# A change to a kernel

A Trainium2 kernel in raw Bass. Each change is traced through the code before it is run; then its result is given, and at the end why.

## The inputs

From the reference program:

~~~python
D_MODEL = 1024
BATCH = 1
SEQ = 512
DEPTH = 1
GRID_W = 64
PLE_DIM = 256
ATT_HEADS = 8
ATT_KV_HEADS = 2
HEAD_DIM = 128
Q_BLOCK = 128
ROPE_THETA = 10000.0
DN_HEADS = 8
DN_DK = 128
DN_DV = 128
CONV_K = 5
CHUNK = 64
EPS = 1e-6
ATT_W = ATT_HEADS * HEAD_DIM
KV_W = ATT_KV_HEADS * HEAD_DIM
DN_KW = DN_HEADS * DN_DK
DN_VW = DN_HEADS * DN_DV
IN_SIZES = (ATT_W, KV_W, KV_W, ATT_W,
            DN_KW, DN_KW, DN_VW, 2 * DN_HEADS, 2 * DN_HEADS, DN_VW,
            D_MODEL, D_MODEL)
IN_W = ATT_W + 2 * KV_W + ATT_W + 2 * DN_KW + DN_VW + 4 * DN_HEADS + DN_VW + 2 * D_MODEL
DEPTH_2 = 2
N_MIXERS = 2
SB_HEADS = 16
SB_HEAD_DIM = D_MODEL // SB_HEADS
DIFF_HEADS = 8
DIFF_HEAD_DIM = D_MODEL // (2 * DIFF_HEADS)
DIFF_V_DIM = 2 * DIFF_HEAD_DIM
ROPE_THETA_2 = 500000.0
ROT_DIM = DIFF_HEAD_DIM // 4
D_FF = -(-8 * D_MODEL // (3 * 256)) * 256
NEG_INF = -1e30
N_SB = (DEPTH_2 + 1) // 2
N_DIFF = DEPTH_2 // 2
_drawn_inputs = setup_inputs
def setup_inputs(seed=0):
    out = dict(first_inputs(seed))
    for name, value in second_inputs(seed + 1).items():
        if name != "x":
            out[name + "_2"] = value
    return out
def setup_inputs(seed=0):
    import zlib
    import numpy as np
    out = dict(_drawn_inputs(seed))
    spreads = {}
    factors = {'q_norm': 8.0,
     'k_norm': 8.0,
     'dn_norm': 3.491,
     'norm_post': 3.733,
     'ple_norm': 4.334,
     'attn_norm_2': 4.256,
     'q_norm_2': 8.0,
     'k_norm_2': 8.0,
     'lambda_q1_2': 4.366,
     'lambda_k1_2': 3.401,
     'lambda_q2_2': 3.251,
     'lambda_k2_2': 8.0,
     'sub_norm_2': 146.119,
     'ffn_norm_2': 4.393}
    for name, (base, spread) in spreads.items():
        noise = np.random.default_rng([zlib.crc32(name.encode()), seed]).standard_normal(out[name].shape)
        drawn = base * np.exp(spread * noise) if base else spread * noise
        out[name] = __import__('jax').numpy.asarray(drawn.astype(out[name].dtype))
    for name, factor in factors.items():
        out[name] = (out[name] * factor).astype(out[name].dtype)
    return out
~~~

## The kernel

This version passes the check below. Parts that the changes do not touch are left out, as marked.

~~~python
import math
from contextlib import ExitStack
import numpy as np
import concourse.bass as bass
from concourse import mybir
F32 = mybir.dt.float32
F32R = mybir.dt.float32r
BF16 = mybir.dt.bfloat16
I32 = mybir.dt.int32
ALU = mybir.AluOpType
ACT = mybir.ActivationFunctionType
AX_X = mybir.AxisListType.X
S = 512
# ... lines 14 to 39 left out
PE_B, DV_B, AC_B, PO_B = 0.86, 0.69, 0.62, 1.25
PE_S2 = 0.46
PE_S, DV_S, AC_S, PO_S = 0.21, 0.34, 0.3, 0.6
MUL, MUL_H = 0.228, 0.117
# ... lines 44 to 50 stand in the diff
MARGIN_1 = 0.0
PRIORITY = {"tail": -2, "deca": -4, "silu": -3, "egat": -3, "att": -2, "conv": -1, "con2": -1, "scan": 0, "out": 1, "prep": 2, "rows": 2, "gate": 3, "load": 4, "halv": 4,
            "rope": 5}
# ... lines 54 to 57 left out
        self.kind, self.key, self.n = kind, key, n
# ... lines 59 to 61 left out
class Slots:
    def __init__(self, n):
        self.held, self.before, self.i = [False] * n, [None] * n, -1
    def ready(self):
        return not all(self.held)
    def take(self):
        n = len(self.held)
        i = next(j % n for j in range(self.i + 1, self.i + 1 + n) if not self.held[j % n])
        self.i, self.held[i] = i, True
        return i, self.before[i]
    def give(self, i, by):
        self.held[i], self.before[i] = False, by
# ... lines 74 to 79 left out
    def take(self):
        i = min((i for i, h in enumerate(self.held) if not h), key=lambda i: self.free_at[i])
        self.held[i] = True
        b = self.ids[i]
        self.order.uses[b] += 1
        self.order.fills[b] += self.told
        u = Use(b, self.order.uses[b], self.order.fills[b])
        u.slot, u.t, u.home = i, self.free_at[i], self
        return u
    def give(self, u):
        self.held[u.slot] = False
        self.free_at[u.slot] = self.order.bank_free[u.b] = self.order.now
class Operand:
    def __init__(self, sem, hi, lo):
        self.sem, self.hi, self.lo = sem, hi, lo
# ... lines 95 to 97 left out
        self.steps, self.at, self.count = [], {}, {}
# ... lines 99 to 104 left out
    def behind(self, *steps):
        self.now = max([self.now] + [s.t for s in steps if s])
    def due(self, t):
        return self.forced or t <= self.clock["PE"] - self.margin
    def add(self, kind, *key, cost=(), after=0.0, u=None):
        n = self.count[kind] = self.count.get(kind, 0) + 1
        st = Step(kind, key, n)
        self.steps.append(st)
        self.at[(kind,) + key] = st
        t = max(self.now, after)
        if u:
            st.u, t = u, max(t, u.t)
        if cost and cost[0][0] == "PE" and self.aside != (kind not in ONE_PASS):
            self.aside = not self.aside
            self.clock["PE"] += CHANGE
        for q, c in cost:
            t = self.clock[q] = max(self.clock[q], t + (HOP if cost[0][0] != "PE" or t > self.now else 0.0)) + c
            if q == "PE" and kind[:3] == "lv_":
                t += TAIL_32
        self.now = st.t = t
        return st
# ... lines 126 to 162 left out
        while any(self.lanes[k][0] for k in (names or list(self.lanes)) if k in self.lanes):
# ... lines 164 to 177 left out
    def flush(self, keep=0):
        while len(self.later) > keep:
            self.later.pop(0)()
def arrange(o, n_pairs):
# ... lines 182 to 227 left out
    def gemm_of(op, order, dones, banks=main):
        o.until(lambda: banks.ready(len(dones)))
        us = [banks.take() for _ in dones]
# ... lines 231 to 240 left out
    def gemm_half(op, where, first, half_done=None, banks=(main, main)):
# ... lines 242 to 246 left out
        for h in range(2):
            if h == 0 or half_done:
                o.until(lambda: banks[h].ready(2))
                us = [banks[h].take() for _ in range(2)]
# ... lines 251 to 305 left out
    def banked(kind, *key, cost, hold=False, bank=None):
        u = (bank or ring).take()
        st = o.add(kind, *key, cost=cost, u=u)
        if not hold:
            (bank or ring).give(u)
        return st
    o.main("start")
    raw_h, k_uses = Operand("u_lo", "u_h", "u_l"), []
    for a in range(4):
        o.clock["AC"] = max(o.clock["AC"], 6.0 + 2.1 * a)
        split(0, [a])
        for k in (2 * a, 2 * a + 1):
            st = o.main("u_x", k, cost=[("AC", AC_B), ("DV", DV_B)])
            raw_h.ready[k], raw_h.t[k] = ("u_lo", st.n), st.t
# ... lines 320 to 326 stand in the diff
        tmp.taken, old = tmp.take()
        o.behind(old)
        st = o.add("ar_in", key, cost=[("AC", AC_B)] * 3, after=u.t)
        st.u, st.old = u, old
        t_in, turned = o.now, o.add("ar_dma", key, cost=[("DMA", 4.0)])
        tmp.n += 1
        turned.u, turned.done = u, ("ar_dma1" if key == "k1" else "ar_dma", 32 * tmp.n)
        o.now = t_in
    def rope_lane(key, u):
        tmp = k1_tmp if key == "k1" else rope_tmp
# ... lines 337 to 342 left out
        i, turned = tmp.taken, o.at["ar_dma", key]
        o.behind(o.at["ar_in", key])
        yield "DV"
        o.add("ar_lo", key, cost=[("DV", DV_B)])
        yield "PE"
        while not ring.ready():
            yield "PE"
        banked("ar_ss", key, cost=[("PE", PE_S2), ("AC", AC_B), ("AC", AC_B)])
        o.behind(turned)
# ... lines 352 to 366 stand in the diff
            if key[0] == "k":
                k_uses.append(u)
            o.spawn("rope1" if key == "k1" else "rope", rope_lane(key, u))
# ... lines 370 to 372 left out
    us = [kbanks.take(), kbanks.take()]
    for k in range(KT):
        for u in us:
# ... lines 376 to 378 left out
    for u, key in zip(us, ("k0", "k1")):
# ... lines 380 to 439 left out
    def decay_lane():
# ... lines 441 to 456 left out
        t_row = o.now
        for d in range(2):
            o.now = t_row
# ... lines 460 to 473 stand in the diff
            while not ring.ready((qb > 0) + (qb < 4)):
                yield hint
            if qb > 1:
                while not uo and (("gate_cum",) not in o.at or not obank_att.ready()):
                    yield hint
                uo = uo or obank_att.take()
                o.behind(o.at["at_t", hd, qb - 2])
                o.add("at_o", hd, qb - 2, cost=[("PE", 0.9)], u=uo)
            t = max(o.now, o.at["at_n", hd, qb - 1].t) if qb else o.now
            if qb:
# ... lines 484 to 491 stand in the diff
                yield "DV"
                o.add("at_n", hd, qb, cost=[("DV", 0.15), ("DV", 0.5)])
        o.behind(o.at["at_t", hd, 3])
# ... lines 495 to 501 stand in the diff
        st = o.add("at_m", hd, cost=[("DV", DV_B)])
        st.u, st.i = uo, o.at["az_out", hd].i
        ua_outs[st.i] += 1
        st.out_n = ua_outs[st.i]
        obank_att.give(uo)
        ua_slots.give(st.i, st)
    def silu_lane(kind, hd, u, i, old):
        for j in range(3):
            yield "AC"
            st = o.add(kind + "_sig", hd, j, cost=[("AC", AC_B)], after=u.t)
            st.u, st.i, st.old = u, i, old
        yield "DV"
        st = o.add(kind + "_out", hd, cost=[("DV", DV_B)])
        st.u, st.i = u, i
# ... lines 516 to 531 left out
        hd, what = i % 8, "qkv"[i // 8]
# ... lines 533 to 548 left out
        st = o.add("cv_act", i, cost=[("DV", DV_B)])
        st.ia, st.ip, st.lane, st.lane_n = ia, ip, lane, sigs[lane]
# ... lines 551 to 570 left out
        st = o.add("cv_sq", i, cost=[("AC", AC_B), ("AC", AC_B)])
        st.ia, st.ip, st.ih, st.h_old = ia, ip, ih, h_old
        yield "DV"
        st = o.add("cv_lo", i, cost=[("DV", DV_B)])
        st.ip, st.ih = ip, ih
# ... lines 576 to 582 left out
        st = banked("cv_r", i, cost=[("PE", PE_S2), ("AC", AC_B), ("AC", AC_B)])
        st.ip, st.ih = ip, ih
        sq_hi.give(ih, st)
        yield "DV"
        st = o.add("cv_n", i, cost=[("DV", DV_B)])
        st.ia, st.ip, st.hd, st.what = ia, ip, hd, what
        st.keep = kept[hd] if what == "k" else None
# ... lines 590 to 617 left out
    def prep_lane(hd):
# ... lines 619 to 622 left out
        _, w_old = work.take()
        ikeep, k_old = kept[hd]
        o.behind(w_old, o.at["cv_n", hd], o.at["cv_n", 8 + hd])
        def add(kind, *key, cost, ring_=True, hold=False):
            st = banked(kind, *key, cost=cost, hold=hold) if ring_ else o.add(kind, *key, cost=cost)
            st.hd, st.keep, st.k_old, st.w_old, st.ib = hd, ikeep, k_old, w_old, decays[hd]
            return st
# ... lines 630 to 640 left out
        st = add("pr_kk", hd, cost=[("PE", 1.7), ("DV", 2 * DV_B), ("DV", 8 * DV_S)], hold=True)
        st.u2 = ring.take()
# ... lines 643 to 665 left out
        st = add("lv_p2", hd, cost=[("PE", 0.64), ("DV", 1.65)], hold=True)
        st.u2 = ring.take()
# ... lines 668 to 676 left out
        st = add("lv_q2", hd, cost=[("PE", 0.61), ("DV", 0.82)])
# ... lines 678 to 686 left out
        def add(kind, s, cost, banked_=True):
            st = banked(kind, hd, s, cost=cost, bank=scan_bank) if banked_ else o.add(kind, hd, s, cost=cost)
            st.hd, st.s, st.keep, st.ou = hd, s, ikeep, ou
            return st
# ... lines 691 to 717 left out
        st = o.add("on_a", hd, cost=[("AC", AC_B)] * 3)
        st.u = ou
# ... lines 720 to 726 left out
        st = banked("on_b", hd, cost=[("PE", PE_S2), ("AC", AC_B), ("AC", AC_B), ("DV", DV_B), ("DV", DV_B)])
        dz_slots.give(hd % 2, st)
    early = Slots(1)
    def early_lane(m, u):
# ... lines 731 to 733 left out
        _, old = early.take()
# ... lines 735 to 748 left out
    for hd in range(8):
# ... lines 750 to 785 left out
        for which in ("ya", "yd"):
# ... lines 787 to 808 left out
        st = o.add("re_hi", which, k, cost=[("AC", AC_B)])
        st.i, st.ld = ld.i, ld
        yield "DV"
        st = o.add("re_lo", which, k, cost=[("DV", DV_B)])
        st.i = ld.i
# ... lines 814 to 843 left out
    for which in ("att", "dn"):
# ... lines 845 to 877 left out
        st = o.main("sq", name, k, cost=[("AC", AC_B)])
        st.src, st.k, st.name, st.first, st.i, st.adder = src, k, name, n == 0, n % 2, None
        st.old, st.last = s["free"][n % 2], s["add"] or ("sq", st.n)
# ... lines 881 to 889 left out
        st = o.main("rstd", name, cost=[("PE", PE_B), ("AC", AC_B), ("AC", AC_B)])
        st.u, st.name, st.last, st.tail = banks.take(), name, sums[name]["add"], sums[name]["tail"]
# ... lines 892 to 947 left out
        st = o.main("fd", name, k, cost=[("AC", AC_B)])
        st.k, st.name = k, name
# ... lines 950 to 958 left out
        st = o.add("z_sig", m, half, cost=[("AC", AC_H)] * 3, after=u.t)
        st.u, st.i, st.old = u, i, old
        u.home.give(u)
        yield
        st = o.add("z_out", m, half, cost=[("DV", DV_H)])
        st.i = i
        yield
        st = o.add("sq", "z", m, half, cost=[("AC", AC_H)])
        st.src, st.k, st.name, st.first, st.i, st.adder = "y", m, "z", False, j, None
        st.old = sums["z"]["free"][j]
    def z_scale(half):
        st = o.add("rstd", "z", half, cost=[("PE", 3 * PE_H), ("AC", AC_H), ("AC", AC_H)])
        st.u, st.name, st.last = ones_bank.take(), "z", sums["z"]["add"]
        st.tail = [o.at["sq", "z", m, half] for m in (6, 7)]
# ... lines 973 to 1024 left out
        while not all(key in o.at for key in ready):
# ... lines 1026 to 1030 left out
        st = o.add("os_lo", name, k, cost=[("DV", DV_B)])
# ... lines 1032 to 1101 left out
    qk, sp, wt, hi = Slots(3), Slots(3), Slots(2), Slots(2)
# ... lines 1103 to 1105 left out
        while m not in qk_of:
# ... lines 1107 to 1138 left out
    acc, factors = {"n": 0}, Slots(4)
    def stick_back(m):
        while m not in qk_of:
            yield
        for kb in range(4):
# ... lines 1144 to 1183 left out
            uo = obs.take()
# ... lines 1185 to 1202 left out
    for m in range(KT):
# ... lines 1204 to 1220 left out
        if m == 0:
            us = gemm_half(h1, lambda j, k: 2 * k + j, 6, None, (Banks(o, [side[1], side[3]]),))
# ... lines 1223 to 1236 left out
        for _ in range(12):
# ... lines 1238 to 1249 left out
    qk, rope_tmp, turns = Slots(3), Slots(2), [0, 0]
# ... lines 1251 to 1259 left out
        st = o.add("br_in", which, m, cost=[("DV", DV_B), ("AC", AC_B)], after=u.t)
        st.u, st.which, st.old, st.i = u, which, t_old, i
# ... lines 1262 to 1275 left out
        st = o.add("br_out", which, m, cost=[("DV", DV_B), ("DV", DV_B)])
        st.which, st.iqk, st.old, st.i = which, iqk, old, i
# ... lines 1278 to 1285 left out
        for qb in range(4):
# ... lines 1287 to 1298 left out
    def mix_lane(m, qb, ip, iat, at_old, iqk):
# ... lines 1300 to 1302 left out
        st = o.add("df_p", m, qb, cost=[("DV", 0.15), ("DV", 0.15), ("DV", 0.15 + 0.3 * f), ("DV", 0.15 + 0.54 * f)])
        st.ip = ip
# ... lines 1305 to 1308 left out
        st = banked("df_t", m, qb, cost=[("PE", 0.11 * (qb + 1)), (engine, 0.2 + 0.5 * f)])
        st.ip, st.iat, st.old = ip, iat, at_old
# ... lines 1311 to 1317 left out
        _, on_old = on_slot.take()
        o.behind(on_old)
        yield "AC PE"
        st = banked("df_o", m, cost=[("PE", 2.2), ("AC", AC_B), ("AC", AC_B)], bank=obk)
        st.iat, st.old = iat, on_old
# ... lines 1323 to 1328 left out
        st = o.add("df_out", m, cost=[("DV", DV_B)])
# ... lines 1330 to 1333 left out
        behind = [("df_out", m)] + [("br_out", "k", 7)] * (m > 2) + [("v_out", 1, 3, 3)] * (m == 7)
# ... lines 1335 to 1339 left out
        for which in "qk":
# ... lines 1341 to 1350 left out
def build(nc, wstream, wba, consts, vecs, cossin, pos, xT, pT, outT):
# ... lines 1352 to 1354 left out
    steps, at = order.steps, order.at
    ctx = ExitStack()
    with ctx:
# ... lines 1358 to 1360 left out
        def sem(name):
            if name not in named:
                named[name] = ctx.enter_context(nc.semaphore(name))
            return named[name]
        filled = [sem(f"filled{b}") for b in range(8)]
# ... lines 1366 to 1368 left out
        with nc.sbuf_tensor("x", [128, KT, S], F32) as x:
# ... lines 1370 to 1374 left out
        with nc.sbuf_tensor("arena", [128, NA, S], F32) as arena:
            pass
        arena_r = sb("arena_r", [128, NA, S], F32R)
        with nc.sbuf_tensor("pad", [128, 2, S], F32) as pad:
            pass
        pad_r = sb("pad_r", [128, 2, S], F32R)
        with nc.sbuf_tensor("GS", [128, 2, S], F32) as GS:
            pass
        GS_r = sb("GS_r", [128, 2, S], F32R)
        with nc.sbuf_tensor("on_t", [128, 2, S], F32) as on_t:
            pass
        on_r = sb("on_r", [128, 2, S], F32R)
        with nc.sbuf_tensor("rv", [128, 2, 2, 128], F32) as rv:
            pass
        rv_r = sb("rv_r", [128, S], F32R)
        with nc.sbuf_tensor("st", [128, 2, 2, 128], F32) as st:
# ... lines 1391 to 1403 left out
        psum = [ps[:, i, :] for i in range(8)]
# ... lines 1405 to 1408 left out
        def A(i, n=None):
            return arena[:, i, :] if n is None else arena[:, i:i + n, :]
        def R(i):
            return arena_r[:, i, :]
# ... lines 1413 to 1435 left out
        def wide(i, n):
            return arena[:, i:i + n, :].rearrange("p a b -> p (a b)").rearrange("p (t n) -> p t n", t=4)
# ... lines 1438 to 1441 left out
        HI = {"hh": [hh[:, k, :] for k in range(KT)], "hl": [hl[:, k, :] for k in range(KT)]}
        for name, first, n in (("ya_h", 0, 8), ("ya_l", 18, 8), ("yd_h", 9, 8), ("mix_h", 0, 8),
                               ("mix_l", 27, 8), ("p_h", 20, 2), ("p_l", 22, 2), ("f_h", 0, 11), ("f_l", 11, 11)):
            HI[name] = [R(first + k) for k in range(n)]
        HI["u_h"] = [R(i) for i in (0, 1, 2, 5, 6, 7, 8, 9)]
        HI["u_l"] = [R(i) for i in (10, 11, 14, 15, 16, 17, 18, 19)]
        sq_acc, sq_tmp, h_rs, h_tmp, k_in = A(22), (A(23), A(24), A(20), A(26)), A(25), (A(20), A(26)), (A(23), A(24))
        HI["yd_l"] = [R(17)] + [R(35 + k) for k in range(6)] + [R(8)]
        HI["oa_h"] = [pad_r[:, 0, :], pad_r[:, 1, :], on_r[:, 0, :], on_r[:, 1, :]] + [R(34 + k) for k in range(4)]
# ... lines 1451 to 1463 stand in the diff
        pad_of, on_o, on_e = [pad[:, 0, :], pad[:, 1, :], X[2], X[4]], A(39), on_t[:, 0, :]
        pad_lo, on_lo, on_hi = [pad_r[:, 0, :], pad_r[:, 1, :], x_r[:, 2, :], x_r[:, 4, :]], on_r[:, 0, :], R(47)
        cv_hi, ar_parts, k1_parts = [R(45), R(46)], (R(44), R(35)), (R(43), R(32))
        def ar_halves(name):
            return k1_parts if name == "k1" else ar_parts
        er_of = [on_t[:, 0, :], on_t[:, 1, :]]
        gate_of = {"att": [X[k] for k in (7, 4, 2, 1, 6, 5, 3, 0)], "dn": [A(27 + k) for k in range(KT)]}
        stage_of = {"ya": [A(26), A(35), A(36)], "yd": [A(26), on_t[:, 0, :], on_t[:, 1, :]]}
        pin, y_, e_ = A(18, 2), [A(9 + i) for i in range(8)], [A(i) for i in range(8)]
        z_of = [A(38), A(39)]
        SQ = {"y": (A(35), [A(36), A(37)], A(40)), "z": (A(35), [A(36), A(37)], A(40)),
# ... lines 1475 to 1484 left out
        qk2_of = [(A(16), A(17)), (A(18), A(19)), (A(23), A(24))]
        br_tmp = [(A(20), A(21), A(22)), (pad[:, 0, :], pad[:, 1, :], on_t[:, 0, :])]
        pp_of, at_of = [A(25, 2), A(27, 2)], [A(29, 4), A(33, 4)]
        f_sl, f_pr = [A(22), A(23)], [A(24), A(25)]
        qw = cols(1)
        gcol, beta, neg_eg, edec, graw = (cols(64) for _ in range(5))
        gt0, gt1 = cols(64), cols(64)
        eglast, alog = cols(64), cols(16)
        mx, sm, ri = cols(16), cols(16), cols(16)
# ... lines 1494 to 1500 stand in the diff
            return ap.rearrange("p (d c) n -> p d c n", d=2)
        def level_mask(s):
# ... lines 1503 to 1505 left out
        Q32 = [slice(32 * q, 32 * q + 32) for q in range(4)]
# ... lines 1507 to 1510 left out
        def halves64(d):
            return (slice(0, 64), slice(64, 128)) if d == 0 else (slice(64, 128), slice(0, 64))
        r2_count = {}
        for q in steps:
            if q.kind == "r2":
# ... lines 1516 to 1521 stand in the diff
            u = at["ar_in", name].u
            return drained[u.b], u.n
# ... lines 1524 to 1532 left out
            def wait_ge(self, s, n):
                if self.seen.get(id(s), 0) < n:
                    self.seen[id(s)] = n
                    self.engine.wait_ge(s, n)
        def sync(sp):
# ... lines 1538 to 1547 left out
            sp.dma_start(A(36, 2), cossin).then_inc(sem("ld_rest"), 16)
            for q in steps:
# ... lines 1550 to 1557 left out
                elif q.kind == "ar_dma":
                    sp.wait_ge(*ar_in_done(q.key[0]))
                    t_, r_ = tmp_of.get(q.key[0], ar_tmp)[0:2]
                    turn_sem = sem(at["ar_dma", q.key[0]].done[0])
                    sp.dma_start(r_[0:128:2, :], t_[1:128:2, :]).then_inc(turn_sem, 16)
                    sp.dma_start(r_[1:128:2, :], t_[0:128:2, :]).then_inc(turn_sem, 16)
                elif q.kind == "br_dma":
                    sp.wait_ge(drained[q.u.b], q.u.n)
                    t_, r_ = br_tmp[q.i][0], br_tmp[q.i][2]
                    turn_sem = sem(q.done[0])
                    for r in (0, 64):
                        sp.dma_start(r_[r:r + 8, :], t_[r + 8:r + 16, :]).then_inc(turn_sem, 16)
                        sp.dma_start(r_[r + 8:r + 16, :], t_[r:r + 8, :]).then_inc(turn_sem, 16)
# ... lines 1571 to 1591 left out
                        sp.wait_ge(sem("pr_d"), w)
# ... lines 1593 to 1595 left out
                elif q.kind == "on_b":
                    hd = q.key[0]
                    sp.wait_ge(sem("on_b"), q.n)
                    sp.dma_start(spill2[:, hd, :], on_o).then_inc(sem("on_out"), 16)
                elif q.kind == "re_ld":
                    which, k = q.key
                    if q.n == 1:
                        sp.wait_ge(sem("ar_out"), 10)
                        sp.wait_ge(sem("on_b"), 7)
# ... lines 1605 to 1620 left out
                elif q.kind == "trig_load":
                    u = at["xo", "ffn0", 1, 7].u
                    sp.wait_ge(drained[u.b], u.n)
                    sp.dma_start(A(32).bitcast(I32), pos).then_inc(sem("ld_pos"), 16)
# ... lines 1625 to 1630 left out
        def tensor(pe):
            w = Waits(pe)
            def mm(out, lhsT, rhs, start, stop):
                return pe.matmul(out, lhsT, rhs, start=start, stop=stop, skip_group_check=True)
# ... lines 1635 to 1637 left out
            for q in steps:
                kind = q.kind
                if kind == "mul":
# ... lines 1641 to 1651 left out
                    hi, lo = HI[q.op.hi][k][:, t], HI[q.op.lo][k][:, t]
# ... lines 1653 to 1656 left out
                    elif q.tell:
                        mm(o, spl[:, s, 1, c], hi, False, True).then_inc(filled[u.b], 1)
                    elif q.pair_mark:
                        mm(o, spl[:, s, 1, c], hi, False, False).then_inc(sem("pairs"), 1)
                    else:
                        mm(o, spl[:, s, 1, c], hi, False, q.last)
                elif kind == "tok":
# ... lines 1664 to 1674 left out
                    for k in (2 * q.q, 2 * q.q + 1):
                        hi, lo = HI[q.op.hi][k], HI[q.op.lo][k]
# ... lines 1677 to 1690 left out
                elif kind == "ar_ss":
# ... lines 1692 to 1695 left out
                    hi, lo = ar_halves(q.key[0])
                    mm(psum[u.b][:, :], ones_r[:, :], hi, True, False)
                    mm(psum[u.b][:, :], ones_r[:, :], lo, False, True).then_inc(filled[u.b], 1)
# ... lines 1699 to 1733 left out
                elif kind == "at_s":
                    hd, qb = q.key
                    u = q.u
# ... lines 1737 to 1745 stand in the diff
                        w.wait_ge(drained[u.b], u.n - 1)
                    w.wait_ge(sem("at_p"), at[("at_n",) + q.key].n)
                    for kb in range(4):
                        c = slice(kb * 128, kb * 128 + 128)
# ... lines 1750 to 1801 left out
                    w.wait_ge(sem("lv_t"), 5 * hd + s)
# ... lines 1803 to 1823 left out
                    w.wait_ge(sem("lv_t"), 5 * q.hd + 5)
# ... lines 1825 to 1829 left out
                elif kind == "lv_p2":
# ... lines 1831 to 1843 left out
                    for c in range(4):
                        for d in range(2):
                            _, ds = pairs32(d)[d]
# ... lines 1847 to 1916 left out
                    w.wait_ge(sem("pr_b"), hd + 1)
# ... lines 1918 to 1954 left out
                elif kind == "rs_col":
                    u, rs = q.u, SQ[f"attn{q.key[0]}"][2]
# ... lines 1957 to 2066 left out
        def vector(dve):
            w = Waits(dve)
            tt, ts, stt = dve.tensor_tensor, dve.tensor_scalar, dve.scalar_tensor_tensor
            def full(u):
                w.wait_ge(filled[u.b], u.f)
# ... lines 2072 to 2079 left out
            for q in steps:
# ... lines 2081 to 2094 left out
                elif kind == "u_x":
                    k = q.key[0]
                    w.wait_ge(sem("u_hi"), k + 1)
                    stt(out=HI["u_l"][k], in0=X[k], scalar=V("norm_pre", k), in1=HI["u_h"][k].bitcast(F32), op0=ALU.mult,
                        op1=ALU.subtract).then_inc(sem("u_lo"), 1)
# ... lines 2100 to 2106 left out
                elif kind == "h_low":
                    k = q.key[0]
                    w.wait_ge(sem("h_hi"), k + 1)
                    tt(hl[:, k, :], h_tmp[k % 2], hh[:, k, :].bitcast(F32), ALU.subtract).then_inc(sem("h_lo"), 1)
# ... lines 2111 to 2114 left out
                elif kind == "h_set":
# ... lines 2116 to 2126 left out
                    tt(wb_lo, wb_raw, wb_hi.bitcast(F32), ALU.subtract).then_inc(sem("setup"), 1)
                elif kind == "ar_lo":
                    hi, lo = ar_halves(q.key[0])
                    w.wait_ge(*ar_in_done(q.key[0]))
                    tt(lo, tmp_of.get(q.key[0], ar_tmp)[2], hi.bitcast(F32), ALU.subtract).then_inc(sem("ar_lo"), 1)
                elif kind == "cv_lo":
                    w.wait_ge(sem("cv_sq"), at["cv_sq", q.key[0]].n)
                    tt(pad_lo[q.ip], pad_of[q.ip], cv_hi[q.ih].bitcast(F32), ALU.subtract).then_inc(sem("cv_lo"), 1)
                elif kind == "on_lo":
                    empty(at["on_a", q.key[0]].u)
                    tt(on_lo, on_e, on_hi.bitcast(F32), ALU.subtract).then_inc(sem("on_lo"), 1)
                elif kind == "ar_rot":
                    done, r_ = at["ar_dma", q.key[0]].done, tmp_of.get(q.key[0], ar_tmp)[1]
                    w.wait_ge(sem(done[0]), done[1])
                    tt(r_, r_, sinA, ALU.mult).then_inc(sem("ar_sin"), 1)
                elif kind == "ar_out":
                    name = q.key[0]
                    t_, r_, rs = tmp_of.get(name, ar_tmp)
# ... lines 2145 to 2156 stand in the diff
                elif kind == "gate_act":
                    u = at["gate_tr",].u
                    da = psum[u.b][:, 0:128].rearrange("p (t n) -> p t n", t=4)[:, :, 16:32]
# ... lines 2160 to 2174 left out
                elif kind == "gate_cum":
# ... lines 2176 to 2180 left out
                    tt(edec, bank[:, 128:192], gcol, ALU.subtract).then_inc(drained[q.u.b], 1)
# ... lines 2182 to 2198 left out
                elif kind in ("az_out", "dz_out"):
                    dst = (ua if kind == "az_out" else dz_of)[q.i]
                    w.wait_ge(sem(kind[:2] + "_sig"), 3 * q.n)
                    tt(dst, psum[q.u.b][:, :], dst, ALU.mult).then_inc(drained[q.u.b], 1)
# ... lines 2203 to 2217 left out
                elif kind == "cv_n":
                    hd = q.hd
                    w.wait_ge(sem("cv_rs"), q.n)
                    if q.what == "q":
                        dst, scale = q_tile[hd % 2], 128.0 ** -0.5
# ... lines 2223 to 2225 left out
                    else:
                        (ik, old), scale = q.keep, 1.0
                        dst = keep_of[ik]["k"]
# ... lines 2229 to 2253 left out
                    dve.transpose(flat(hT), flat(hX)).then_inc(sem("lv_t"), 1)
                elif kind == "lv_x":
                    full(q.u)
                    tt(hX, hX, n32(psum[q.u.b][:, 0:256]), ALU.subtract).then_inc(drained[q.u.b], 1)
                    empty(q.u)
                    dve.transpose(flat(hT), flat(hX)).then_inc(sem("lv_t"), 1)
# ... lines 2260 to 2262 left out
                    w.wait_ge(sem("lv_t"), 5 * q.hd + 5)
# ... lines 2264 to 2266 left out
                elif kind == "lv_p2":
# ... lines 2268 to 2275 left out
                    for d in range(2):
                        _, ds = pairs32(d)[d]
# ... lines 2278 to 2316 left out
                    tt(o_, o_, dz_of[q.key[0] % 2], ALU.mult).then_inc(sem("on_b"), 1)
# ... lines 2318 to 2354 left out
                elif kind == "sq" and q.adder == "sq_dve":
                    acc, tmp, _ = SQ[q.name]
# ... lines 2357 to 2423 left out
                elif kind == "st_a":
                    m, kb = q.key
                    n, acc = S - 128 * kb, o8[m][:, 128 * kb:S]
# ... lines 2427 to 2463 left out
                elif kind == "trig_b":
                    i, j = q.key
                    kq, dst, quarter = ((A(34), sin2, 0.0), (A(35), cos2, 0.25))[i]
# ... lines 2467 to 2520 left out
                elif kind == "br_rot":
                    done, r_ = at[("br_dma",) + q.key].done, br_tmp[q.i][2]
# ... lines 2523 to 2526 left out
                elif kind == "br_out":
                    t_, rs, r_ = br_tmp[q.i]
                    w.wait_ge(sem("br_cos"), at[("br_rot",) + q.key].n)
                    w.wait_ge(rope.sem, rope.n)
                    tt(t_, t_, r_, ALU.add).then_inc(rope.sem, rope.up())
# ... lines 2532 to 2535 left out
                    tt(qk2_of[q.iqk][q.which == "k"], t_, rs, ALU.mult).then_inc(sem("br_out"), 1)
# ... lines 2537 to 2569 left out
        def scalar(act):
# ... lines 2571 to 2573 left out
            def copy(out, in_):
                return act.activation(out, in_, ACT.Copy)
            def full(u):
                w.wait_ge(filled[u.b], u.f)
# ... lines 2578 to 2613 left out
            for q in steps:
                kind = q.kind
                if kind == "w_hi":
# ... lines 2617 to 2626 left out
                    copy(spl[:, p % 2, 0, c], raw[:, p % 2, c]).then_inc(sem("w_hi"), 1)
# ... lines 2628 to 2640 left out
                elif kind == "h_cp":
                    u = at["h_col",].u
                    full(u)
                    copy(rs_col, psum[u.b][:, 0:4]).then_inc(drained[u.b], 1)
                elif kind == "h_x":
                    k = q.key[0]
                    w.wait_ge(sem("norm_mul"), k + 1)
                    copy(hh[:, k, :], h_tmp[k % 2]).then_inc(sem("h_hi"), 1)
# ... lines 2649 to 2654 left out
                elif kind == "ar_in" and q.key[0][0] == "k":
                    i = int(q.key[0][1])
                    empty(q.u)
                    if q.old:
                        w.wait_ge(sem("ar_out"), q.old.n)
                    t_, r_, rs = tmp_of.get(q.key[0], ar_tmp)
                    f(rs, k_in[i], ACT.Square)
                    f(ar_halves(q.key[0])[0], k_in[i], ACT.Square)
                    f(t_, k_in[i], ACT.Identity, scale=V("k_norm")).then_inc(sem("ar_in"), 1)
                elif kind == "ar_in":
                    t_, r_, rs = ar_tmp
                    name = q.key[0]
                    full(q.u)
                    if q.old:
                        w.wait_ge(sem("ar_out"), q.old.n)
                    if q.n == 3:
                        w.wait_ge(sem("setup"), 3)
                    f(rs, psum[q.u.b][:, :], ACT.Square)
                    f(ar_halves(name)[0], psum[q.u.b][:, :], ACT.Square)
# ... lines 2674 to 2679 stand in the diff
                    full(u)
                    f(g3(beta), db, ACT.Exp, scale=-1.0).then_inc(sem("gate_act"), 1)
                    empty(u)
# ... lines 2683 to 2696 left out
                elif kind == "at_t":
                    full(q.u)
                    copy(att_pt, psum[q.u.b][:, :].rearrange("p (k q) -> p k q", k=4)).then_inc(drained[q.u.b], 1)
                elif kind in ("az_sig", "dz_sig"):
# ... lines 2701 to 2705 left out
                    if j == 0 and q.old and kind == "dz_sig":
                        w.wait_ge(sem("on_b"), q.old.n)
                    sigmoid_step(j, out, psum[q.u.b][:, :] if j == 0 else out, kind, q.n)
                elif kind == "cv_in":
# ... lines 2710 to 2712 left out
                    copy(pad_of[q.ip], psum[q.u.b][:, :]).then_inc(drained[q.u.b], 1)
# ... lines 2714 to 2734 left out
                elif kind in ("tr_k", "tr_v"):
# ... lines 2736 to 2739 left out
                    copy(keep_of[ik]["kt" if kind == "tr_k" else "v"], psum[q.u.b][:, :]).then_inc(drained[q.u.b], 1)
                elif kind == "pr_a":
# ... lines 2742 to 2745 left out
                    f(G_of[d], GS[:, d, :], ACT.Exp).then_inc(sem("pr_eg"), 1)
                elif kind == "pr_e":
                    hd, d = q.key
                    w.wait_ge(sem("pr_d"), at["pr_g", hd, d].n)
# ... lines 2750 to 2755 left out
                elif kind == "pr_b":
# ... lines 2757 to 2759 left out
                    i.then_inc(sem("pr_b"), 1)
                elif kind == "lv_m":
                    full(q.u)
                    copy(hM, n32(psum[q.u.b][:, 0:256])).then_inc(drained[q.u.b], 1)
# ... lines 2764 to 2766 left out
                    w.wait_ge(sem("lv_t"), 5 * q.hd + 5)
# ... lines 2768 to 2770 left out
                elif kind == "lv_p1":
                    full(q.u)
                    copy(hM[:, 0:4, :], n32(psum[q.u.b][:, 0:128])).then_inc(drained[q.u.b], 1)
                elif kind == "lv_q1":
                    full(q.u)
                    copy(M64, n64(psum[q.u.b][:, 0:256])).then_inc(drained[q.u.b], 1)
# ... lines 2777 to 2798 left out
                elif kind == "os_hi":
# ... lines 2800 to 2808 left out
                    copy(HI[name + "_h"][k], o8[k]).then_inc(sem("os_hi"), 1)
                elif kind == "re_hi":
# ... lines 2811 to 2818 left out
                    copy(HI[which + "_h"][k], stage_of[which][q.i]).then_inc(sem("re_hi"), 1)
# ... lines 2820 to 2842 left out
                elif kind == "yd_out":
                    m = q.key[0]
                    w.wait_ge(sem("yd_add"), m + 1)
                    copy(HI["mix_h"][m], gate_of["att"][m]).then_inc(sem("mix_hi"), 1)
                elif kind == "sq":
                    acc, tmp, _ = SQ[q.name]
# ... lines 2849 to 2868 left out
                elif kind == "rs_col":
                    full(q.u)
                    copy(rs_col, psum[q.u.b][:, 0:4]).then_inc(drained[q.u.b], 1)
                elif kind == "p_hi":
                    k = q.key[0]
                    w.wait_ge(sem("ld_p"), 16)
                    copy(HI["p_h"][k], pin[:, k, :]).then_inc(sem("p_hi"), 1)
                elif kind == "e_out":
                    full(q.u)
                    copy(e_[q.key[0]], psum[q.u.b][:, :]).then_inc(drained[q.u.b], 1)
                elif kind == "r1_hi":
                    k = q.key[0]
                    w.wait_ge(sem("r1"), k + 1)
                    copy(hh[:, k, :], X[k]).then_inc(sem("r1_hi"), 1)
# ... lines 2883 to 2909 left out
                elif kind == "st_h":
# ... lines 2911 to 2914 left out
                    copy(sp_hi[q.ih][0][:, 0:n], sp_of[isp][:, 0, 0:n]).then_inc(sem("st_hi"), 1)
                elif kind == "st_f":
                    n = S - 128 * q.key[1]
                    full(q.u)
                    if q.old:
                        w.wait_ge(sem("st_acc"), q.old.acc)
# ... lines 2921 to 2930 left out
                elif kind == "f_u":
# ... lines 2932 to 2934 left out
                    copy(HI["f_h"][q.k], f_pr[q.i]).then_inc(sem("f_hi"), 1)
# ... lines 2936 to 2976 left out
        def gpsimd(po):
# ... lines 2978 to 2983 left out
            for q in steps:
                kind = q.kind
                if kind == "ar_rot":
                    done, t_ = at["ar_dma", q.key[0]].done, tmp_of.get(q.key[0], ar_tmp)[0]
                    w.wait_ge(sem(done[0]), done[1])
                    tt(t_, t_, cosA, ALU.mult).then_inc(sem("ar_cos"), 1)
                elif kind == "pr_g":
                    hd, d = q.key
                    w.wait_ge(sem(f"g_ld{d}"), 16 * (hd + 1))
                    if hd > 1:
                        w.wait_ge(sem("pr_b"), hd - 1)
                        t = at["lv_q2", hd - 2].u
                        w.wait_ge(drained[t.b], t.n)
                    tt(g4(B_of[q.ib][d]), g4(GS[:, d, :]), bc4(C["off_u" if d == 0 else "off_l"]), ALU.add) \
                        .then_inc(sem("pr_d"), 1)
                elif kind == "pr_q":
                    hd, d = q.key
                    e0, LG = (d * 8 + hd) * 4, G_of[d]
# ... lines 3002 to 3006 left out
                    tt(keep_of[q.keep][f"qe{d}"], q_tile[hd % 2], LG, ALU.mult).then_inc(sem("pr_qe"), 1)
                elif kind == "lv_0":
                    w.wait_ge(sem("pr_b"), q.n)
# ... lines 3010 to 3014 left out
                        w.wait_ge(sem("lv_t"), 5 * hd + 1)
# ... lines 3016 to 3036 left out
                elif kind == "sq" and q.adder == "sq_pool":
                    acc, tmp, _ = SQ[q.name]
                    w.wait_ge(sem("sq"), q.n)
                    w.wait_ge(sem(q.last[0]), q.last[1])
                    tt(acc, acc, tmp[q.i], ALU.add).then_inc(sem("sq_pool"), 1)
# ... lines 3042 to 3047 left out
                elif kind == "br_rot":
# ... lines 3049 to 3053 left out
                    t_ = br_tmp[q.i][0]
                    tt(t_, t_, cos2 if q.key[0] == "q" else cosk, ALU.mult).then_inc(sem("br_cos"), 1)
# ... lines 3056 to 3111 left out
    for hd in range(8):
# ... lines 3113 to 3159 left out
    for name, key in (("q_norm", "q_norm"), ("k_norm", "k_norm"), ("dn_norm", "dn_norm"), ("sub_norm", "sub_norm_2")):
# ... lines 3161 to 3197 left out
~~~

## The check

Each version is built for the chip and then run in the instruction-level simulator with its race detector on. The run must end, and the outputs must be finite and agree with the reference within bounds. A version can fail by a data race, a semaphore race, a deadlock, NaN or inf, wrong values, a read of memory that it has not written, or a refusal by the build. The simulator fills memory that was never written with NaN and refuses most reads of bytes that still belong to an earlier tile. The race detector takes semaphore waits and drains, with what follows from them, as order. Queue order serves between TensorE's matmuls and transposes, except in the row-tile case below; on another engine it does not order a compute instruction's write after an earlier compute instruction's read, whatever the distance. It also counts as data races, when nothing orders them, two engines on one PSUM bank and 32-partition quadrant, reads included; two matmuls from different row tiles of one tiling mode into one bank and quadrant; and two Pool instructions in which different Q7 cores both read or both write the same 16 partitions, the cores being counted from each operand's start partition. A wait on an engine's compute instruction covers its earlier compute instructions. Most reads of SBUF or PSUM bytes last written under another tensor's name are refused, padding included.

## Change 1, to the kernel above

~~~diff
--- before.py
+++ after.py
@@ -44,7 +44,7 @@
 PE_H, DV_H, AC_H = 0.44, 0.41, 0.37
 HOP = 0.08
 CHANGE = 0.088
-ONE_PASS = ("mul", "tok", "ar_ss", "cv_r", "on_b", "st_w", "st_t")
+ONE_PASS = ("mul", "tok", "ar_ss", "at_s", "cv_r", "on_b", "st_w", "st_t")
 TAIL_32 = 0.4
 MARGIN = 0.0
 SLACK = 1.0
@@ -320,7 +320,7 @@
         for k in range(2 * a - 4, 2 * a - 2):
             if k >= 0:
                 o.main("norm_sq", k, cost=[("AC", AC_B), ("DV", DV_B)])
-    rope_tmp, k1_tmp, q_slots = Slots(1), Slots(1), Slots(2)
+    rope_tmp, k1_tmp, q_slots = Slots(1), Slots(1), Slots(1)
     rope_tmp.n = k1_tmp.n = 0
     def rope_in(key, u):
         tmp = k1_tmp if key == "k1" else rope_tmp
@@ -352,15 +352,17 @@
         yield "DV"
         o.add("ar_rot", key, cost=[("DV", DV_B), ("PO", PO_B)])
         yield "DV"
-        iq, q_old = None, None
+        o.add("ar_out", key, cost=[("DV", DV_B), ("DV", DV_B)])
+        yield "AC"
+        q_old = None
         if key[0] == "q":
             while not q_slots.ready():
-                yield "DV"
-            iq, q_old = q_slots.take()
+                yield "AC"
+            _, q_old = q_slots.take()
             o.behind(q_old)
-        st = o.add("ar_out", key, cost=[("DV", DV_B), ("DV", DV_B)])
-        st.iq, st.q_old = iq, q_old
-        tmp.give(i, st)
+        o.add("ar_hi", key, cost=[("AC", AC_B)]).q_old = q_old
+        yield "DV"
+        tmp.give(i, o.add("ar_low", key, cost=[("DV", DV_B)]))
     def a_rope(key):
         def done(u):
             u.t = o.clock["PE"]
@@ -460,14 +462,14 @@
             o.add("g_ld", 0, d, cost=[("DMA", 3.0)])
     o.spawn("decay", decay_lane())
     ua_slots, dz_slots = Slots(2), Slots(2)
-    keep, work, acc, pads, decs, sq_hi = Slots(2), Slots(1), Slots(2), Slots(4), Slots(2), Slots(2)
+    keep, work, acc, pads, decs, sq_hi = Slots(2), Slots(1), Slots(2), Slots(4), Slots(1), Slots(2)
     kept, scan_last, ua_outs = {}, {}, [0, 0]
     taps, sigs = {"cv_kq": 0, "cv_v": 0}, {"cv_kq": 0, "cv_v": 0}
     def att_lane(hd):
-        while ("ar_out", f"q{hd}") not in o.at:
+        while ("ar_low", f"q{hd}") not in o.at:
             yield
-        o.behind(o.at["ar_out", f"q{hd}"])
-        iq, uo = o.at["ar_out", f"q{hd}"].iq, None
+        o.behind(o.at["ar_low", f"q{hd}"])
+        uo = None
         for qb in range(5):
             hint = "AC DV PE"
             yield hint
@@ -484,8 +486,8 @@
                 banked("at_t", hd, qb - 1, cost=[("PE", 0.45), ("AC", AC_B)])
                 o.now = t
             if qb < 4:
-                st = banked("at_s", hd, qb, cost=[("PE", PE_B), ("DV", DV_B)], hold=True)
-                st.iq, us = iq, st.u
+                st = banked("at_s", hd, qb, cost=[("PE", 3 * MUL), ("DV", DV_B)], hold=True)
+                us = st.u
                 yield "AC"
                 o.add("at_e", hd, qb, cost=[("AC", AC_B)]).u = us
                 ring.give(us)
@@ -495,7 +497,7 @@
         yield "PE"
         o.add("at_o", hd, 3, cost=[("PE", 0.9)], u=uo)
         yield "DV"
-        q_slots.give(iq, o.at["at_s", hd, 3])
+        q_slots.give(0, o.at["at_s", hd, 3])
         while ("az_out", hd) not in o.at:
             yield "DV"
         o.behind(o.at["az_out", hd])
@@ -1451,13 +1453,14 @@
         HI["ob_h"] = [GS_r[:, 0, :], GS_r[:, 1, :], rv_r[:, :]] + [R(i) for i in (20, 21, 22)] + [pad_r[:, 0, :], HI["hh"][7]]
         for name in ("oa", "ob"):
             HI[name + "_l"] = [R(8 + k) for k in range(KT)]
-        kT, vtok, q_of, ar_tmp = [A(27), A(28)], wide(29, 2), [A(31), A(32)], (A(33), A(34), A(35))
+        k_split, q_split = [(R(41), R(27)), (R(42), R(28))], (R(31), R(32))
+        vtok, ar_tmp = wide(29, 2), (A(33), A(34), A(35))
         tmp_of = {"k1": (on_t[:, 1, :], A(22), A(32))}
         cosA, sinA = A(36), A(37)
         att_p, att_pt, ua = X[0], X[3].rearrange("p (k q) -> p k q", k=4), X[5:7]
         keep_of = [{n: A(9 * i + j) for j, n in enumerate(("k", "v", "kt", "X0", "X1", "AT0", "AT1", "qe0", "qe1"))}
                    for i in range(2)]
-        B_of, G_of, TM = [[A(18), A(19)], [A(41), A(42)]], [A(20), on_t[:, 1, :]], A(21)
+        B_of, G_of, TM = [[A(18), A(19)]], [A(20), on_t[:, 1, :]], A(21)
         TA, M64 = n64(TM[:, 0:256]), n64(TM[:, 256:512])
         (hB, hM), (hC0, hC1), (hT, hX) = ((n32(A(i)[:, 0:256]), n32(A(i)[:, 256:512])) for i in (22, 23, 24))
         hC, q_tile, acc_of, dz_of = (hC0, hC1), [A(25), A(43)], [A(38), X[1]], [A(26), A(40)]
@@ -1494,7 +1497,7 @@
         rs_col, l1, l2 = cols(4), cols(1), cols(1)
         q2w, subw, turn_q, turn_k = cols(1), cols(1), cols(1), cols(1)
         X01 = [A(9 * i + 3, 2).rearrange("p d (c n) -> p d c n", c=4) for i in range(2)]
-        B01 = [A(i, 2).rearrange("p d (c n) -> p d c n", c=4) for i in (18, 41)]
+        B01 = [A(i, 2).rearrange("p d (c n) -> p d c n", c=4) for i in (18,)]
         def two(u, n):
             return ps[:, u.b:u.b + 2, 0:n]
         def dc32(ap):
@@ -1516,6 +1519,13 @@
                 r2_count[q.key] = 1 + sum(1 for k, _ in r2_count if k % 2 == q.key[0] % 2)
         def hcols(h):
             return slice(0, S) if h is None else slice(256 * h, 256 * h + 256)
+        rs_count, n_rs = {}, 0
+        for q in steps:
+            if q.kind in ("ar_ss", "ar_hi"):
+                n_rs += 1
+                rs_count[(q.kind,) + q.key] = n_rs
+        def split_of(name):
+            return q_split if name[0] == "q" else k_split[int(name[1])]
         def ar_in_done(name):
             if name[0] == "k":
                 return sem("ar_in"), int(name[1]) + 1
@@ -1737,9 +1747,11 @@
                     if u.n > 1:
                         w.wait_ge(drained[u.b], u.n - 1)
                     if qb == 0:
-                        w.wait_ge(sem("ar_out"), at["ar_out", f"q{hd}"].n)
-                    mm(psum[u.b][:, :], q_of[q.iq][:, qb * 128:qb * 128 + 128], kT[hd // 4], True, True) \
-                        .then_inc(filled[u.b], 1)
+                        w.wait_ge(sem("ar_out"), max(at["ar_low", c].n for c in (f"q{hd}", f"k{hd // 4}")))
+                    c, (k_hi, k_lo) = slice(qb * 128, qb * 128 + 128), k_split[hd // 4]
+                    mm(psum[u.b][:, :], q_split[0][:, c], k_hi, True, False)
+                    mm(psum[u.b][:, :], q_split[0][:, c], k_lo, False, False)
+                    mm(psum[u.b][:, :], q_split[1][:, c], k_hi, False, True).then_inc(filled[u.b], 1)
                 elif kind == "at_t":
                     u = q.u
                     if u.n > 1:
@@ -2145,12 +2157,14 @@
                     w.wait_ge(sem("ar_cos"), at["ar_rot", name].n)
                     w.wait_ge(sem("ar_sin"), at["ar_rot", name].n)
                     tt(t_, t_, r_, ALU.add).then_inc(sem("ar_sum"), 1)
-                    w.wait_ge(sem("ar_sum"), q.n)
-                    w.wait_ge(sem("ar_rs"), at["ar_ss", name].n)
-                    if q.q_old:
-                        full(q.q_old.u)
-                    dst = q_of[q.iq] if name[0] == "q" else kT[int(name[1])]
-                    tt(dst, t_, rs, ALU.mult).then_inc(sem("ar_out"), 1)
+                    w.wait_ge(sem("ar_sum"), 2 * q.n - 1)
+                    w.wait_ge(sem("ar_rs"), rs_count["ar_ss", name])
+                    tt(r_, t_, rs, ALU.mult).then_inc(sem("ar_sum"), 1)
+                elif kind == "ar_low":
+                    name = q.key[0]
+                    hi, lo = split_of(name)
+                    w.wait_ge(sem("ar_rs"), rs_count["ar_hi", name])
+                    tt(lo, tmp_of.get(name, ar_tmp)[1], hi.bitcast(F32), ALU.subtract).then_inc(sem("ar_out"), 1)
                 elif kind == "gate_mm":
                     full(q.u)
                     tt(A(40)[0:32, :], psum[q.u.b][0:32, :], h_rs[0:32, :], ALU.mult).then_inc(drained[q.u.b], 1)
@@ -2674,6 +2688,12 @@
                     f(t_, psum[q.u.b][:, :], ACT.Identity, scale=qw).then_inc(drained[q.u.b], 1)
                 elif kind == "ar_ss":
                     rstd_of(q.u, tmp_of.get(q.key[0], ar_tmp)[2], 128).then_inc(sem("ar_rs"), 1)
+                elif kind == "ar_hi":
+                    name = q.key[0]
+                    w.wait_ge(sem("ar_sum"), 2 * at["ar_out", name].n)
+                    if q.q_old:
+                        full(q.q_old.u)
+                    copy(split_of(name)[0], tmp_of.get(name, ar_tmp)[1]).then_inc(sem("ar_rs"), 1)
                 elif kind == "gate_act":
                     u = at["gate_tr",].u
                     db = psum[u.b][:, 0:128].rearrange("p (t n) -> p t n", t=4)[:, :, 0:16]
~~~

### Trace

1. The hunks in order.
 - `ONE_PASS` gains `"at_s"` (cost model only).
 - `q_slots` goes from 2 slots to 1.
 - The rope lane issues `ar_out`, then new `ar_hi` (ACT) and `ar_low` (DVE). The temporary is given back at `ar_low`.
 - `decs` goes from `Slots(2)` to `Slots(1)`.
 - `att_lane` keys on `ar_low`, and its cost becomes three passes. The slot give uses index 0.
 - `kT` and `q_of` are replaced by `k_split` (R41, R27, R42, R28) and `q_split` (R31, R32).
 - `B_of` and `B01` lose their second entry (A41, A42).
 - `rs_count` numbers `ar_ss` and `ar_hi` on `ar_rs`.
 - `at_s` becomes three matmuls into one bank. DVE and ACT get new branches; `ar_sum` counts 2 per name, and `ar_out` is now incremented by `ar_low`.

2. `ar_sum`. For the n-th `ar_out`, the add increments to 2n-1, `w.wait_ge(sem("ar_sum"), 2 * q.n - 1)` follows, and the multiply into `r_` increments to 2n. For n=1 the values are 1 and 2, for n=5 they are 9 and 10, and for n=10 they are 19 and 20. The multiply overwrites `r_`, which the add read on the same engine; the 2n-1 wait orders that. `ar_hi` waits `2 * at["ar_out", name].n`, the multiply itself. These counts agree.

3. `ar_rs`. Both `ar_ss` and `ar_hi` increment it from ACT, and `rs_count` walks `steps`, the order in which ACT issues. If k0 and k1 interleave as ss, ss, hi, hi, the values are 1, 2, 3, 4, and each wait names its own position. One engine makes every increment in order, so no different increment can satisfy a wait early.

4. `ar_out`. It now comes only from `ar_low`, once per name, ten in all; `sp.wait_ge(sem("ar_out"), 10)` is still reachable. `ar_in` waits `q.old.n`, and `q.old` is the `ar_low` that `tmp.give` stored, so both count the same kind. The next `ar_in` and the swap DMA behind it thus follow the last read of `r_` by `ar_hi` (through `ar_low`'s `ar_rs` wait) and by `ar_low`.

5. Is `q_split` rewritten under a running matmul? `ar_hi` for head hd does `full(q.q_old.u)`, with `q_old` the previous head's `at_s` for qb 3. The only `filled` increment sits on the third matmul, so it covers every read of R31 and R32. `ar_low` writes R32 after `ar_hi`'s increment. That reuse is ordered.

6. R32 is also k1's `rs` (`tmp_of` has A(32)) and `k1_parts`. Before, the first q went to A(31) only; now q0's `ar_low` writes R32. k1's `ar_out` reads A(32) on DVE, and DVE queue order alone does not order a write after a read. When k1's `ar_out` precedes q0's, q0's `ar_hi` waits for an `ar_sum` value that contains k1's, and `ar_low` waits on that `ar_hi`. The k ropes are spawned first and q0 must wait for k0's temporary, so that order is the expected one.

7. Names and legality. `at_s` reads R41, R27, R42, R28, R31 and R32, all written through `arena_r` by `ar_hi` or `ar_low`. Its wait is `max` over the q and k `ar_low` numbers. Start flags are True, False, False in one held bank with 512 fp32 columns, one 2 KiB bank, which the Trainium skill gives as the limit for a matmul output. `ar_low` subtracts `hi.bitcast(F32)` as `ar_lo` does. The three products drop only lo times lo, so precision should hold.

8. Could `Slots(1)` for q stall the ordering program? `att_lane` gives the slot after `at_o` 3, and `at_o` waits for `("gate_cum",)` in `o.at`. Until then q1's lane holds `rope_tmp`, and a third q would be stuck. Where `gate_cum` is emitted relative to the q products is left out; a hang is possible but not shown.

9. `decs` and `B_of`. Every head now uses `ib` = 0, so `pr_g` of head hd overwrites A(18) and A(19), which head hd-1 used. The writer is Pool: `tt(g4(B_of[q.ib][d]), g4(GS[:, d, :]), ...)`. Its printed waits are `g_ld{d}` at 16*(hd+1), and only `if hd > 1` also `pr_b` at hd-1 and the drain of `at["lv_q2", hd - 2]`. These are reuse guards at distance two, fitting the two former slots.

10. By hand. hd=0: no reuse. hd=1: formerly A(41), A(42), no guard needed; now A(18), A(19), and the `if` skips the guard, so only the GS load is awaited. hd=4: `pr_b` at 3 means heads 0 to 2, and `lv_q2` is head 2's; head 3's use is not named. hd=7: `pr_b` at 6, and `lv_q2` of head 5; head 6's is missing. The guard lags by one head everywhere.

11. Can another wait stand in? Taking the slot in `decs` orders only the list of steps; `Slots.give` stores `by`, and no printed line turns it into a device wait for `pr_g`. Pool's own `lv_0` of head hd-1 waits `sem("pr_b"), q.n`, so if `pr_g` hd stands behind it on Pool, what precedes `pr_b` of hd-1 is covered. The GS load orders readers of GS, a different buffer, on its printed `pr_d` wait. Nothing printed covers uses between `pr_b` and `lv_q2` of head hd-1, yet the old guard went out to `lv_q2`, which suggests the buffer is in use on DVE after `pr_b`. The lines that read B01 and the place of `decs.give` are left out, so the extent of the overlap is not fixed.

12. Does the freed A41/A42 meet another owner early? Printed early users such as the u halves up to 19 and rope 33 to 35, 43, 44, 32 miss them; later phases are left out.

13. Weighing. The new rope semaphores, the q split and the matmul group close on printed lines. The single decay slot does not: `pr_g` still guards at distance two, and head 1 not at all. The forecast is an unordered Pool write of `B_of[0]` against head hd-1's reads, a data race. A stall in the ordering program through `gate_cum` ranks second. A pass remains possible if Pool's other waits happen to cover the last reader; the riskiest access then is `pr_g` for head 1.

Verdict before the run: it fails with a data race (chance of passing: 38 in 100).

### Result

The version failed with a data race.

~~~text
RaceCondition: Single-core race (core 0)
READ(arena) without proper synchronization with prior op WRITE(arena) which is Pool instruction #28, but this READ is only synchronized with Pool instructions through #25.
Prior Instruction I-22074 :  PL TensorTensor wait:S[g_ld0]>=32 out=[dt.float32@arena_set+9216:[[24576, 128], [1, 512]]] in=[dt.float32@GS_set:[[1024, 128], [1, 512]], dt.float32@cst_set+1152:[[1792, 128], [0, 4], [1, 128]]] op=AluOpType.add  update:S[pr_d]++1
Current Instruction I-1579 :  PE Matmult wait:S[lv_t]>=5 out=[dt.float32@ps_set+132096:[[4096, 32], [1, 32]]] in=[dt.float32@arena_set+12288:[[24576, 32], [1, 32]], dt.float32@arena_set+9248:[[24576, 32], [1, 32]]] start_tensor_calc=True stop_tensor_calc=True tile_size=(32, 32) tile_position=(0, 32) 
~~~

## Trying a fix

Steps 9 and 10 found it. `g_ld0>=32` marks head 1's `pr_g`, writing arena+9216, A(18); the PE matmul waiting `lv_t>=5` likely belongs to head 0 and reads 9248 there. The guard must name head `hd - 1`, from head 1 on.

~~~diff
--- before.py
+++ after.py
@@ -3011,7 +3011,7 @@
                     hd, d = q.key
                     w.wait_ge(sem(f"g_ld{d}"), 16 * (hd + 1))
-                    if hd > 1:
-                        w.wait_ge(sem("pr_b"), hd - 1)
-                        t = at["lv_q2", hd - 2].u
+                    if hd > 0:
+                        w.wait_ge(sem("pr_b"), hd)
+                        t = at["lv_q2", hd - 1].u
                         w.wait_ge(drained[t.b], t.n)
                     tt(g4(B_of[q.ib][d]), g4(GS[:, d, :]), bc4(C["off_u" if d == 0 else "off_l"]), ALU.add) \
~~~

`pr_g` now follows the previous head's `pr_b` and the drain of its `lv_q2`, likely after the last use of `B_of`. The main risk is a deadlock, if the left-out `decs.give` stands before `lv_q2` and Pool work of that head is queued behind `pr_g`; the old guard suggests otherwise. A later owner of A(41) or A(42), now holding k halves, could still race. A pass is more likely than not. Chance of passing: 77 in 100.

The patched version passed the check.

The pass confirms that the guard of `pr_g`, one head too far back, was the fault. The patch cures it and keeps the single decay slot; it gives up the overlap of a head's `pr_g` with the previous head's solve, which the change's shared planes rule out anyway. The forecast guessed at the left-out `decs.give`; no deadlock arose. The lines that read `B_of` are left out too, so that the drain of `lv_q2` follows their last use rests on the pass and not on printed code. It was not run on a chip.

## Why change 1 failed

A write into a reused buffer has to be ordered after the last uses of its previous user, and in a pool of one slot that user is the head just before. The slot class orders the list of steps; it issues no device wait. Before the change, neighbouring heads used different planes, A(18) and A(19) or A(41) and A(42), so a guard two heads back, absent for the first two heads, was enough.

On a chip, engines run independently and order only by semaphores, as the Trainium skill states, so head 0 could read head 1's decays: real harm, not run.

The trace in hindsight. Steps 9 and 10 decided it, and both hold. Step 11 left the overlap unfixed because the lines reading those planes are left out; the message supplies a reader, a PE matmul, where the step had guessed DVE ("in use on DVE after `pr_b`"). Step 8's doubt about a stall through `gate_cum` is answered: the failing version was built and ran to the race, and the patched version passed with the same single q slot. Step 12's doubt about A(41) and A(42) did not surface in the patched version.

To carry over. When a rotating buffer is cut from two copies to one, check that each wait guarding its reuse moves from the user two turns back to the one just before, including the first-trip condition that skips the guard, unless another wait already orders the write after that user.
